# A change to a kernel

A Trainium2 kernel in raw Bass. Each change is traced through the code before it is run; then its result is given, and at the end why.

## The inputs

From the reference program:

~~~python
D_MODEL = 1024
BATCH = 1
SEQ = 256
DEPTH = 2
RMS_EPS = 1e-6
Q_BLOCK = 128
NEG_INF = -1e30
T5_BUCKETS = 32
T5_MAX_EXACT = T5_BUCKETS // 2
T5_MAX_DISTANCE = 1024
DIFF_HEADS = 4
DIFF_HEAD_DIM = 64
DIFF_QK_WIDTH = DIFF_HEADS * 2 * DIFF_HEAD_DIM
DIFF_V_WIDTH = DIFF_HEADS * 2 * DIFF_HEAD_DIM
MOBA_HEADS = 4
MOBA_HEAD_DIM = 128
MOBA_BLOCK = 256
MOBA_TOPK = 3
MOBA_Q_CHUNK = 32
MOBA_WIDTH = MOBA_HEADS * MOBA_HEAD_DIM
MLA_HEADS = 8
MLA_Q_RANK = 256
MLA_KV_RANK = 128
MLA_NOPE_DIM = 64
MLA_ROPE_DIM = 32
MLA_V_DIM = 64
MLA_WIDTH = MLA_HEADS * MLA_V_DIM
ROPE_THETA = 10000.0
N_BRANCH = 3
BRANCH_WIDTH = 512
N_BIAS_HEADS = DIFF_HEADS + MOBA_HEADS
D_FF = 4 * D_MODEL
IN_SPLITS = (DIFF_QK_WIDTH, DIFF_QK_WIDTH, DIFF_V_WIDTH,
             MOBA_WIDTH, MOBA_WIDTH, MOBA_WIDTH,
             MLA_Q_RANK, MLA_KV_RANK, MLA_ROPE_DIM,
             N_BRANCH * D_MODEL)
IN_OFFSETS = tuple(sum(IN_SPLITS[:i + 1]) for i in range(len(IN_SPLITS) - 1))
def setup_inputs(seed=0):
    out = dict(first_inputs(seed))
    for name, value in second_inputs(seed + 1).items():
        if name != "x":
            out[name + "_2"] = value
    return out
def setup_inputs(seed=0):
    import zlib
    import numpy as np
    out = dict(_drawn_inputs(seed))
    spreads = {}
    factors = {'mla_q_norm': 6.193,
     'mla_kv_norm': 3.008,
     'dn_a_log_2': 5.673,
     'dn_norm_2': 64.0,
     'rk_w2_2': 8.0,
     'rk_a0_2': 4.594,
     'rk_k_k_2': 24.247,
     'rk_k_a_2': 9.051,
     'rk_ln_w_2': 64.0,
     'rk_ln_b_2': 64.0,
     'hy_conv_b_2': 8.0,
     'hy_ffn_b1_2': 7.375,
     'hy_ffn_b2_2': 5.408,
     'hy_ffn_b3_2': 5.146,
     'hy_ffn_freq_2': 8.0,
     'hy_deltas_2': 5.603,
     'ple_norm_2': 4.477,
     'ln_g_2': 4.058,
     'ln_b_2': 3.922}
    for name, (base, spread) in spreads.items():
        noise = np.random.default_rng([zlib.crc32(name.encode()), seed]).standard_normal(out[name].shape)
        drawn = base * np.exp(spread * noise) if base else spread * noise
        out[name] = jnp.asarray(drawn.astype(out[name].dtype))
    for name, factor in factors.items():
        out[name] = (out[name] * factor).astype(out[name].dtype)
    return out
~~~

## The kernel

This version passes the check below. Parts that the changes do not touch are left out, as marked.

~~~python
import math
import numpy as np
import concourse.bass as bass
from concourse import mybir
from concourse.alu_op_type import AluOpType as ALU
FP32 = mybir.dt.float32
FP32R = mybir.dt.float32r
INT32 = mybir.dt.int32
ACT = mybir.ActivationFunctionType
AX = mybir.AxisListType
P = 128
S = 256
TT = S // P
D = 1024
# ... lines 15 to 22 left out
Q_RANK, KV_RANK, NOPE, ROPE, VDIM = 256, 128, 64, 32, 64
# ... lines 24 to 53 left out
def const_tables():
# ... lines 55 to 85 left out
    inv = np.power(f32(10000.0), -np.arange(ROPE // 2, dtype=f32) * f32(2.0) / f32(ROPE)).astype(f32)
    out["inv_freq"] = np.repeat(inv[None, :], P, 0)
# ... lines 88 to 121 left out
    for which, tables in sets.items():
# ... lines 123 to 135 left out
class Signal:
    def __init__(self, counts, nc, name, step=1):
        self.counts, self.name, self.sem, self.step, self.n = counts, name, nc.alloc_semaphore(name), step, 0
# ... lines 139 to 151 left out
    def wait_ge(self, *events):
        for event in events:
            name, value = (self.name, self.n) if event is self else self.counts.value(event)
            if value > self.passed.get(name, 0):
                self.passed[name] = value
                self.engine.wait_ge(self.counts.signals[name].sem, value)
# ... lines 158 to 166 left out
class Kernel:
# ... lines 168 to 171 left out
        self.A = Engine(counts, nc, "scalar_done", nc.scalar)
# ... lines 173 to 219 left out
    def claim(self, *use, bank=None, warm=0):
# ... lines 221 to 227 left out
        for _ in range(warm):
# ... lines 229 to 258 left out
        before = [q for q in range(p % SLOTS, p, SLOTS) if self.pieces[q] is not None]
# ... lines 260 to 274 left out
        p, nc, A = self.cut_high, self.nc, self.A
# ... lines 276 to 298 left out
    def low_up_to(self, name):
        while self.cut_low <= self.piece[name]:
            self.low_of_next()
# ... lines 302 to 311 left out
    def pair(self, use, piece, xT, ready, kt=KT, bank=None, warm=0):
        T = self.T
        b = self.claim(*use, bank=bank, warm=warm)
# ... lines 315 to 342 left out
    def token_tile(self, use, pieces, t, xT, n, ready, last):
        T = self.T
        for half in range(len(pieces)):
            parts = pieces[half]
            b, k0, kt = self.claim(*use, half, t), 0, sum(m for _, m in parts)
            for name, m in parts:
# ... lines 349 to 356 left out
                elif last:
# ... lines 358 to 362 left out
    def turn_tensor(self, use, src, tiles, ready, t=None, reverse=None, groups=None, warm=0):
        nc, T = self.nc, self.T
        for t in range(TT) if t is None else [t]:
            for g in groups or range(0, tiles, 4):
                b = self.claim(*use, t, g, warm=0 if g else warm)
# ... lines 368 to 377 left out
        nc, A = self.nc, self.A
# ... lines 379 to 400 left out
        nc, A = self.nc, self.A
# ... lines 402 to 423 left out
        nc, A = self.nc, self.A
# ... lines 425 to 488 left out
def first_pieces(k):
# ... lines 490 to 497 left out
    for l in range(DEPTH):
        wi, wo, wu, wd = w_in[:, l], w_out[:, l], w_up[:, l], w_down[:, l]
        for at, n in enumerate(PROJECTIONS[l]):
# ... lines 501 to 507 left out
            elif n == 4:
# ... lines 509 to 526 left out
    small, rows = k.small_loaded, k.rows_loaded
# ... lines 528 to 566 left out
def first_tensor(k, f):
    nc, T, table = k.nc, k.T, k.table
    for l in range(DEPTH):
# ... lines 570 to 573 left out
        for t in range(TT):
            turn_normed_tensor(k, f, ("mlp", l), t, warm=10 * t)
        mlp_tensor(k, f, l)
def turn_normed_tensor(k, f, tag, t, warm=0):
    k.turn_tensor(("normed", *tag), split(f.flat_junk, TT, D), KT, lambda t, g: [("normed_by", *tag, t, g // 4)], t, warm=warm)
def by_tiles_tensor(k, f, name, ready, between=None):
    T = k.T
    for t in range(TT):
        b = k.claim(*name, t, warm=6 if between and t == 0 else 0)
        for j, (part, m) in enumerate(k.halves_of(name)):
            if between and (t, j) == (0, 1):
                between()
# ... lines 586 to 591 left out
            elif t == 1:
# ... lines 593 to 608 left out
def projections_tensor(k, f, l):
    nc, T = k.nc, k.T
    T.wait_ge(("tables_loaded",))
    h_ready = k.turned("normed", "mix", l)
    turn_normed_tensor(k, f, ("mix", l), 0, warm=5 * l)
    if l == 0:
        turn_normed_tensor(k, f, ("mix", l), 1)
    for at, n in enumerate(PROJECTIONS[l]):
        if l and at == 0:
            by_tiles_tensor(k, f, ("v", l, n), h_ready, lambda: turn_normed_tensor(k, f, ("mix", l), 1))
        elif n in (2, 5):
            k.token_major(("v", l, n), k.halves_of(("v", l, n)), f.hT, WB, h_ready)
        else:
            for m in range(2):
                k.pair(("qk", l, n, m), ("qk", l, n, m), f.hT, h_ready, warm=7 if l + n + m == 0 else 0)
# ... lines 624 to 629 left out
        elif n == 3:
            low_turned_tensor(k, f, l)
        elif n == 4:
# ... lines 633 to 716 left out
    for step in FILL_ORDER:
        yield from gate(k, f, l, step) if isinstance(step, int) else branch(k, f, l, *step)
def attention_tensor(k, f, l):
    nc, T, table = k.nc, k.T, k.table
    k.ring = 6
    fill = filling(gate_tensor, branch_tensor, k, f, l)
    def scores(maps, fills):
# ... lines 724 to 737 left out
        for _ in range(fills):
            next(fill, None)
# ... lines 740 to 746 left out
        rows, rot_rows = slice(64 * (h % 2), 64 * (h % 2) + 64), slice(32 * (h % 4), 32 * (h % 4) + 32)
        return [(f.knT[rows, h // 2, :], f.qnT[rows, h // 2, :]), (f.krT[rot_rows, :], f.qrT[rot_rows, h // 4, :])]
    def weighted(job):
# ... lines 750 to 757 left out
        next(fill, None)
# ... lines 759 to 765 left out
        next(fill, None)
    def heads_turned(g):
        for j in range(4):
            b = k.claim("headsT", l, g, j, warm=7 if g + j == 0 else 0)
# ... lines 770 to 773 left out
    for job, (g, h) in enumerate(JOBS):
        if g < 2:
            scores(maps_of(job), len(maps_of(job)))
        elif h % 2 == 0:
            scores(maps_of(job) + maps_of(job + 1), 1)
        else:
            next(fill, None)
# ... lines 781 to 792 left out
def mlp_tensor(k, f, l):
    nc, T = k.nc, k.T
    acc = [k.claim("mlp", l, t, half, bank=2 * t + half) for t in range(TT) for half in range(2)]
    for i in range(TURNS):
        for j in range(2):
            k.pair(("up", l, i, j), ("up", l, i, j), f.hT, k.turned("normed", "mlp", l), bank=4 + j)
# ... lines 799 to 829 left out
def first_vector(k, f):
    nc, V = k.nc, k.V
    nc.vector.memset(f.rel, 1.0).then_inc(*V("rel_ones"))
    for l in range(DEPTH):
# ... lines 834 to 846 left out
        k.turn_vector(("normed", "mlp", l), f.hT, KT, 0, [0])
        normed_vector(k, f, ("mlp", l), f.mlp_pre, 1, ("mlp_rows_loaded", l))
        k.turn_vector(("normed", "mlp", l), f.hT, KT, 0, [4])
        k.turn_vector(("normed", "mlp", l), f.hT, KT, 1)
        k.low_of_next()
        mlp_vector(k, f, l)
def first_normed_vector(k, f, tag, weight_loaded, *ready, pieces=0):
    nc, V, x = k.nc, k.V, f.x
    normed = split(f.flat_junk, TT, D)
    V.wait_ge(V, *ready)
    nc.vector.scalar_tensor_tensor(normed[:, 1, :], x[:, 1, :], 1.0, x[:, 1, :], ALU.mult, ALU.mult,
# ... lines 858 to 860 left out
    for t in range(TT):
        nc.vector.scalar_tensor_tensor(normed[:, t, :], x[:, t, :], f.stats[:, 2 + t:3 + t], f.pre, ALU.mult, ALU.mult
# ... lines 863 to 866 left out
    k.turn_vector(("normed", *tag), f.hT, KT)
# ... lines 868 to 898 left out
def projections_vector(k, f, l):
# ... lines 900 to 904 left out
    for at, n in enumerate(PROJECTIONS[l]):
# ... lines 906 to 921 left out
        elif n == 3:
            low_turned_vector(k, f, l)
        elif n == 4:
# ... lines 925 to 1018 left out
def attention_vector(k, f, l):
    nc, V, stats = k.nc, k.V, f.stats
    fill = filling(gate_vector, branch_vector, k, f, l)
# ... lines 1022 to 1039 left out
    def steps(count):
        for _ in range(count):
            next(fill, None)
# ... lines 1043 to 1130 left out
def mlp_vector(k, f, l):
# ... lines 1132 to 1144 left out
    for t in range(TT):
# ... lines 1146 to 1150 left out
        if l + 1 < DEPTH:
            if t:
                k.turn_vector(("normed", *tag), f.hT, KT, 0, [0])
            normed_vector(k, f, tag, f.pre, t, ("pre_loaded", l + 1))
    if l + 1 < DEPTH:
        k.turn_vector(("normed", *tag), f.hT, KT, 0, [4])
        k.turn_vector(("normed", *tag), f.hT, KT, 1)
def first_scalar(k, f):
    nc, A = k.nc, k.A
    for l in range(DEPTH):
# ... lines 1161 to 1168 left out
        for t in range(TT):
            weigh_scalar(k, f, ("mix", l), 1, t, ("wo", l, 1, t))
            add_normed_scalar(k, f, ("mix", l), t)
            if t:
                k.turn_scalar(("normed", "mlp", l), f.hT, KT, 0, [0])
            normed_scalar(k, f, ("mlp", l), t, ("added_to_x", "mix", l, t))
        k.turn_scalar(("normed", "mlp", l), f.hT, KT, 0, [4])
        k.turn_scalar(("normed", "mlp", l), f.hT, KT, 1)
# ... lines 1177 to 1183 left out
    nc, A = k.nc, k.A
# ... lines 1185 to 1187 left out
def first_normed_scalar(k, f, tag, *ready, pieces=0):
    nc, A = k.nc, k.A
# ... lines 1190 to 1195 left out
    k.turn_scalar(("normed", *tag), f.hT, KT)
def normed_scalar(k, f, tag, t, added):
    nc, A, stats = k.nc, k.A, f.stats
# ... lines 1199 to 1207 left out
    nc, A, stats = k.nc, k.A, f.stats
# ... lines 1209 to 1212 left out
    nc, A = k.nc, k.A
# ... lines 1214 to 1217 left out
def projections_scalar(k, f, l):
    nc, A, stats = k.nc, k.A, f.stats
# ... lines 1220 to 1223 left out
    for at, n in enumerate(PROJECTIONS[l]):
# ... lines 1225 to 1240 left out
        elif n == 3:
# ... lines 1242 to 1245 left out
        elif n == 4:
# ... lines 1247 to 1250 left out
    nc, A, stats = k.nc, k.A, f.stats
# ... lines 1252 to 1266 left out
    nc, A, stats = k.nc, k.A, f.stats
# ... lines 1268 to 1276 left out
def gate_scalar(k, f, l, n):
    nc, A = k.nc, k.A
# ... lines 1279 to 1284 left out
    elif n >= 8:
        A.wait_ge(("free", "branch", l, 0, (n - 8) // 2, 2 * (n % 2)))
    elif l:
# ... lines 1288 to 1291 left out
    nc, A = k.nc, k.A
# ... lines 1293 to 1300 left out
def attention_scalar(k, f, l):
    nc, A = k.nc, k.A
    fill = filling(gate_scalar, branch_scalar, k, f, l)
    def scores(n):
# ... lines 1305 to 1310 left out
        elif n >= 8:
            steps(1)
    def steps(count):
        for _ in range(count):
            next(fill, None)
# ... lines 1316 to 1357 left out
def mlp_scalar(k, f, l):
    nc, A = k.nc, k.A
# ... lines 1360 to 1373 left out
    for t in range(TT):
# ... lines 1375 to 1377 left out
        if l + 1 < DEPTH:
            if t:
                k.turn_scalar(("normed", "mix", l + 1), f.hT, KT, 0, [0])
            normed_scalar(k, f, ("mix", l + 1), t, ("added_to_x", "mlp", l, t))
    if l + 1 < DEPTH:
        k.turn_scalar(("normed", "mix", l + 1), f.hT, KT, 0, [4])
        k.turn_scalar(("normed", "mix", l + 1), f.hT, KT, 1)
def first_gpsimd(k, f):
    for l in range(DEPTH):
        for step in FILL_ORDER + LAST_BRANCH:
# ... lines 1388 to 1409 left out
        self.rows = take(3, D)
# ... lines 1411 to 1415 left out
def close_pieces(k, i):
    ple_w, w_out, ple_gate = (k.dram[name].rearrange("l (k p) n -> p l k n", p=P)[:, i] for name in ("ple_w", "w_out_2", "ple_gate"))
    if i == 0:
        for half in range(2):
            k.by_rows(("w_out_2", i, half), w_out, half * WB)
    else:
        for j in range(2):
            for half in range(2):
                k.rows(("w_out_2", i, half, j), w_out, j * (KT // 2), KT // 2, half * WB, WB)
# ... lines 1425 to 1444 left out
def w_out_tensor(k, i, c, t):
    pieces = [k.halves_of(("w_out_2", i, half)) for half in range(2)]
    k.token_tile(("w_out_2", i), pieces, t, c.hT, WB, k.turned("mixedT", i), t == CLOSE_ORDER[i][1])
# ... lines 1448 to 1473 left out
def joined_vector(k, i, c, t, half):
    nc, V, x = k.nc, k.V, c.x
    cut = slice(half * WB, (half + 1) * WB)
    V.wait_ge(("w_out_2", i, half, t))
    nc.vector.scalar_tensor_tensor(x[:, t, cut], x[:, t, cut], ALPHA, k.bank("w_out_2", i, half, t), ALU.mult, ALU.add,
                                   accum_out=c.stats[:, 8 + 2 * t + half:9 + 2 * t + half]).then_inc(*V("free", "w_out_2", i, half, t))
# ... lines 1480 to 1497 left out
def close_vector(k, i, c, meanwhile=None):
# ... lines 1499 to 1505 left out
    if i == 0:
# ... lines 1507 to 1511 left out
        k.low_up_to(("ple_w", i, 1))
# ... lines 1513 to 1515 left out
        k.low_up_to(("ple_gate", i, 0, 0))
        centred_vector(k, i, c, then)
        k.turn_vector(("xT", i), c.hT, KT, first)
    else:
# ... lines 1520 to 1525 left out
        k.low_up_to(("ple_w", i, 0))
# ... lines 1527 to 1529 left out
        k.low_up_to(("ple_w", i, 1))
        k.turn_vector(("xT", i), c.hT, KT, first)
        k.low_up_to(("ple_gate", i, 0, 0))
    layer_normed_vector(k, i, c, then)
    k.turn_vector(("xT", i), c.hT, KT, then)
    k.low_up_to(("ple_gate", i, 1, 0))
# ... lines 1536 to 1543 left out
    for half in range(2):
# ... lines 1545 to 1550 left out
        if half == 0:
            k.low_up_to(("ple_gate", i, 1, 1))
# ... lines 1553 to 1556 left out
    nc, A, stats = k.nc, k.A, c.stats
# ... lines 1558 to 1605 left out
        self.rows = split(rows, BLOCK, 8, BLOCK)
        self.compact, self.inner, self.terms = (split(narrow[:, j * P:(j + 1) * P], 8, BLOCK) for j in range(3))
        self.X32, self.XT32, self.NX32, self.NX64 = (split(rows[:, j * 8 * QUAD:(j + 1) * 8 * QUAD], 8, QUAD) for j in range(4))
RK_UNITS = [(d, step) for d in range(2) for step in range(TT)]
class EvenPlaces:
    def __init__(self, k, x):
# ... lines 1612 to 1626 left out
        rows, XT, masked = take(BLOCK * 8 * BLOCK), take(8, P), take(8, P)
        quads = split(k.words_at((k.words - 8 * QUAD) // 8 * 8, 8 * QUAD), 8, QUAD)
        self.U, self.work, self.rhs = take(WB), take(WB), take(WB)
        self.inverse_dn = Inverse(XT, masked, rows, quads, self.U)
# ... lines 1631 to 1641 left out
        self.AT, self.NT, self.decay = take(8, P), take(8, P), take(8, P)
# ... lines 1643 to 1677 left out
def even_pieces(k):
# ... lines 1679 to 1688 left out
    for half in range(2):
        k.hold(("w_out_2", 0, 0, half), ("o", "rk", 0, TT - 1), ("decayed", 1))
# ... lines 1691 to 1707 left out
class Filler:
    def __init__(self, *steps):
        self.steps = chain(*steps)
    def __call__(self, n=1):
        for _ in range(n):
            next(self.steps, None)
# ... lines 1714 to 1743 left out
def four_tensor(k, use, left, right, *ready, warm=0):
    nc, T = k.nc, k.T
    b = k.claim(*use, warm=warm)
    T.wait_ge(*ready)
    for h in range(4):
        ins = nc.tensor.matmul(b[:, h * P:(h + 1) * P], left(h), right(h), start=True, stop=True)
    ins.then_inc(*T(*use))
# ... lines 1751 to 1757 left out
def l2_tensor(k, e, tag, squares, sel):
# ... lines 1759 to 1762 left out
    b = k.claim("l2", *tag, warm=7 if tag == ("kk",) else 0)
# ... lines 1764 to 1771 left out
    rows = P // n
# ... lines 1773 to 1787 left out
def rows_tensor(k, e, v, tag, d, warm=0):
    nc, T = k.nc, k.T
    select = split(k.table("select"), BLOCK, P)
    for g, rows in enumerate(row_groups(d)):
        b = k.claim("rows", *tag, g, warm=0 if g else warm)
# ... lines 1793 to 1800 left out
def nx_tensor(k, v, tag, warm=0):
    nc, T = k.nc, k.T
    b = k.claim("nx", *tag, warm=warm)
    T.wait_ge(("masked", *tag), ("x", *tag))
    for u in range(8):
        ins = nc.tensor.matmul(b[:, u * QUAD:(u + 1) * QUAD], v.masked[:, u, :], v.X32[:, u, :], start=True, stop=True)
    ins.then_inc(*T("nx", *tag))
def xnx_tensor(k, v, tag, warm=0):
    nc, T = k.nc, k.T
    b = k.claim("xnx", *tag, warm=warm)
# ... lines 1811 to 1814 left out
def quads_tensor(k, v, tag, NT, d, warm=(0, 0)):
    nc, T = k.nc, k.T
    for j, (lead, then) in enumerate(quad_pairs(d)):
        b = k.claim("nx64", *tag, j, warm=0 if j else warm[0])
        T.wait_ge(("x32", *tag))
        rows, out = quad_rows(lead), quad_rows(then)
# ... lines 1821 to 1823 left out
    for j, (lead, then) in enumerate(quad_pairs(d)):
        b = k.claim("xnx64", *tag, j, warm=0 if j else warm[1])
        T.wait_ge(("free", "nx64", *tag, j), ("xt32", *tag))
        rows, out = quad_rows(then), quad_rows(lead)
# ... lines 1828 to 1833 left out
def solve_tensor(k, v, NT, tag, inv, which, rhs, U, work, width, fill, *ready, warm=(0, 2, 2)):
# ... lines 1835 to 1837 left out
    steps = ((v.XT, rhs, whole, whole, ready), (NT, U, first, then, [("solved", *tag, 0)]),
             (v.XT, work, then, then, [("solved", *tag, 1)]))
    for j, (mats, right, rows, out, wait) in enumerate(steps):
        b = k.claim("solve", *tag, j, warm=warm[j])
        T.wait_ge(("inverted", *inv), *wait)
# ... lines 1843 to 1846 left out
def even_tensor(k, e):
    nc, T, table = k.nc, k.T, k.table
    for t in range(TT):
        k.turn_tensor(("even_xT",), e.x, KT, lambda t, g: [("added_to_x", "mlp", DEPTH - 1, t, g // 4)], t, warm=3 * t)
    h_ready = k.turned("even_xT")
    for part in range(3):
        for m0 in (0, 2):
            k.pair(("conv", part, m0), ("conv", part, m0), e.hT, h_ready, warm=0 if part + m0 else 5)
    k.ring = 6
    fill = Filler(silu_tensor(k, e, "dn"), shifted_tensor(k, e))
# ... lines 1857 to 1866 left out
    fill, gate = Filler(prepared_tensor(k, e)), Filler(silu_tensor(k, e, "rk"))
# ... lines 1868 to 1874 left out
def delta_tensor(k, e, d, fill, gate=None):
    nc, T, table = k.nc, k.T, k.table
    incl, g, beta = k.inclusive(d), e.g(d), e.beta(d)
    for name, left in (("Gc", incl), ("Gsum", table("ones"))):
        b = k.claim(name, d)
        T.wait_ge(("g_ready",))
        nc.tensor.matmul(b[:, 0:8], left, g, start=True, stop=True).then_inc(*T(name, d))
    fill()
    for c in range(TT):
        four_tensor(k, ("decay", d, c), lambda h: g[:, c, h:h + 1].to_broadcast([P, P]), lambda h: incl)
    fill()
    fill(2)
    for c in range(TT):
        cut = slice(c * P, (c + 1) * P)
        for right, name in ((0, "AT"), (1, "NT")):
            four_tensor(k, (name, d, c), lambda h: e.qkvT[:, 1, h, cut], lambda h: e.qkvT[:, right, h, cut], ("l2_done", "k"))
        four_tensor(k, ("beta", d, c), lambda h: beta[:, c, h:h + 1].to_broadcast([P, P]), lambda h: table("ident"))
        if d:
            gate()
            fill()
    inv = ("dn", d)
    if d == 0:
        fill(3)
    else:
        gate()
    rows_tensor(k, e, e.inverse_dn, inv, d, warm=4 if d else 3)
# ... lines 1901 to 1908 stand in the diff
    state = lambda h: e.state[:, h * P:(h + 1) * P]
    for step in range(TT):
        c = step if d == 0 else TT - 1 - step
        cut, tag = slice(c * P, (c + 1) * P), ("dn", d, step)
        if step:
# ... lines 1914 to 1921 stand in the diff
            fill()
        else:
            four_tensor(k, ("qS", *tag), lambda h: e.qkvT[:, 0, h, cut], state)
def w_lora_tensor(k, e, d):
    nc, T = k.nc, k.T
    rows = slice(64 * d, 64 * d + 64)
    for m0 in (0, 2):
        b = k.claim("w_lora", d, m0)
        T.wait_ge(("lora_tanh",))
        for j in range(2):
            ins = nc.tensor.matmul(b[:, j * S:(j + 1) * S], e.lora[rows, 0, (m0 + j) * P:(m0 + j + 1) * P], e.loraT[rows, 0, :],
                                   start=True, stop=True)
        ins.then_inc(*T("w_lora", d, m0))
def prepared_tensor(k, e):
    nc, T, table = k.nc, k.T, k.table
    for m0 in (0, 2):
        b = k.claim("a_lora", m0)
        T.wait_ge(("shifted_done", 6))
        for j in range(2):
            ins = nc.tensor.matmul(b[:, j * S:(j + 1) * S], e.lora[0:LORA, 1, (m0 + j) * P:(m0 + j + 1) * P], e.loraT[0:LORA, 1, :],
                                   start=True, stop=True)
        ins.then_inc(*T("a_lora", m0))
    yield
    yield
    yield
    yield from l2_tensor(k, e, ("kk",), e.tmp, table("head_sel"))
    w_lora_tensor(k, e, 0)
    yield
    tokens_tensor(k, ("rk_v",), e.rkvT[:, 2], lambda n=1: None)
    yield
    b = k.claim("bonus")
    T.wait_ge(("bonus_terms",))
    for t in range(TT):
        for m in range(4):
            ins = nc.tensor.matmul(b[:, 8 * t + 2 * m:8 * t + 2 * m + 2], e.tmp[:, m, t * P:(t + 1) * P], table("head_sel"),
                                   start=True, stop=True)
    ins.then_inc(*T("bonus"))
    yield
    w_lora_tensor(k, e, 1)
    yield
    yield
    yield
    for h in range(0, RK_HEADS, 2):
        matrices_tensor(k, e, 0, range(h, h + 2))
        yield
def rwkv_tensor(k, e):
    for n in range(len(RK_UNITS) + 1):
        tag, v = ("rk", *RK_UNITS[n - 1]), e.inverse_rk[(n - 1) % 2]
# ... lines 1970 to 1976 stand in the diff
        more(6, 7)
        if n:
            quads_tensor(k, v, tag, e.M[(n - 1) % 2][:, :, 0, :], tag[1], warm=(3, 3) if n == len(RK_UNITS) else (0, 0))
            pair_sums_tensor(k, e, n - 1, "a_sums")
        if n < len(RK_UNITS):
            rows_tensor(k, e, e.inverse_rk[n % 2], ("rk", *RK_UNITS[n]), RK_UNITS[n][0], warm=4 if n == 1 else 0)
        if n:
            solved_tensor(k, e, n - 1)
def chunk(d, step):
    return step if d == 0 else TT - 1 - step
def matrices_tensor(k, e, n, heads):
    nc, T = k.nc, k.T
    d, step = RK_UNITS[n]
    c = chunk(d, step)
    cut, tag = slice(c * P, (c + 1) * P), ("rk", d, step)
    for h in heads:
        hr = slice(64 * (h % 2), 64 * (h % 2) + 64)
        b = k.claim("M", *tag, h)
        T.wait_ge(("decayed", d))
        for j, left in enumerate((e.dbT[d], e.dkT[d])):
            ins = nc.tensor.matmul(b[:, j * 2 * P:(j + 1) * 2 * P], left[hr, h // 2, cut], e.arT[d][hr, h // 2, :, cut],
                                   start=True, stop=True)
        ins.then_inc(*T("M", *tag, h))
def pair_sums_tensor(k, e, n, name):
    nc, T = k.nc, k.T
    d, step = RK_UNITS[n]
# ... lines 2003 to 2006 left out
    b = k.claim(name, *tag, warm=2 if name == "o" and step else 0)
    T.wait_ge(("M_masked", *tag), ("tokens_done", "rk_v", 0), ("tokens_done", "rk_v", 1), *([("state", "rk", d)] if step else []),
              *([("solved", *tag, 2)] if name == "o" else []))
# ... lines 2010 to 2019 left out
def second_calls(step):
    calls = iter((lambda: None, step))
    def call(n=1):
        next(calls, lambda: None)()
    return call
def solved_tensor(k, e, n):
    nc, T = k.nc, k.T
    d, step = RK_UNITS[n]
# ... lines 2028 to 2031 left out
    fill = second_calls(turn if n == len(RK_UNITS) - 1 else lambda: None)
# ... lines 2033 to 2037 left out
    if n == len(RK_UNITS) - 1:
# ... lines 2039 to 2110 left out
def substitute_vector(k, v, tag, d, between=()):
# ... lines 2112 to 2114 left out
    for g, rows in enumerate(row_groups(d)):
        V.wait_ge(("free", "rows", *tag, g))
        for j in rows if d == 0 else reversed(rows):
# ... lines 2118 to 2126 left out
            for column, step in between:
# ... lines 2128 to 2149 left out
def solve_vector(k, tag, U, n, width, fill):
# ... lines 2151 to 2154 left out
    rows = halves_in_order(tag[1])[1]
    nc.vector.tensor_tensor(U[rows], U[rows], split(k.bank("solve", *tag, 2)[:, 0:n * width], n, width)[rows], ALU.subtract
                            ).then_inc(*V("solved", *tag, 2))
# ... lines 2158 to 2182 left out
    fill = Filler(silu_vector(k), shifted_vector(k, e))
# ... lines 2184 to 2196 left out
    fill = Filler(prepared_vector(k, e))
# ... lines 2198 to 2250 left out
def delta_vector(k, e, d, fill):
# ... lines 2252 to 2264 left out
            nc.vector.tensor_scalar(decay[:, 4 * c + h, :], b[:, h * P:(h + 1) * P], Gc[:, c, h:h + 1], 0.0, ALU.subtract, ALU.min
                                    ).then_inc(*V())
        V.same("free", "decay", d, c)
    fill()
    V.wait_ge(("decay_exp", d))
    nc.vector.tensor_tensor(decay, decay, incl.unsqueeze(1).to_broadcast([P, 8, P]), ALU.mult).then_inc(*V())
    fill(2)
    for c in range(TT):
        us = slice(4 * c, 4 * c + 4)
        for name, dst in (("AT", e.AT), ("NT", NT)):
            V.wait_ge((name, d, c), V)
            nc.vector.tensor_tensor(dst[:, us], split(k.bank(name, d, c), 4, P), decay[:, us], ALU.mult).then_inc(*V("free", name, d, c))
        V.wait_ge(("beta", d, c), V)
        nc.vector.tensor_tensor(NT[:, us], NT[:, us], split(k.bank("beta", d, c), 4, P), ALU.mult).then_inc(*V("free", "beta", d, c))
        if d:
            fill()
    V.wait_ge(V)
    nc.vector.tensor_tensor(NT, NT, strict.unsqueeze(1).to_broadcast([P, 8, P]), ALU.mult).then_inc(*V())
    inv, v = ("dn", d), e.inverse_dn
    V.same("NT_made", *inv)
    if d == 0:
        fill(1)
    compact_vector(k, v, inv)
    fill(4 if d else 2)
    substitute_vector(k, v, inv, d)
# ... lines 2290 to 2296 stand in the diff
        c = step if d == 0 else TT - 1 - step
        tag = ("dn", d, step)
        vs = split(e.v_tok[:, c, :], 4, P)
        if step == 0:
            V.wait_ge(("tokens_done", "v", 1))
            nc.vector.tensor_tensor(rhs4, vs, bc(beta[:, c, :]), ALU.mult).then_inc(*V("rhs", *tag))
        else:
            V.wait_ge(("kS", *tag), ("eG", d))
            nc.vector.tensor_tensor(rhs4, split(k.bank("kS", *tag), 4, P), bc(eG[:, c, :]), ALU.mult).then_inc(*V("free", "kS", *tag))
            V.wait_ge(V)
            nc.vector.tensor_tensor(rhs4, vs, rhs4, ALU.subtract).then_inc(*V())
            V.wait_ge(V)
# ... lines 2309 to 2314 stand in the diff
            next(normed, None)
            fill.finish()
            compact_vector(k, e.inverse_rk[0], ("rk", *RK_UNITS[0]))
        o = e.o_dn[:, c, :]
        V.wait_ge(("o", *tag))
        if d == 0:
            ins = nc.vector.tensor_copy(o, k.bank("o", *tag))
        else:
            ins = nc.vector.tensor_tensor(o, o, k.bank("o", *tag), ALU.add)
        ins.then_inc(*V("free", "o", *tag))
        if step == 0:
            V.same("delta_out", d, c)
            V.wait_ge(("eG", d))
            nc.vector.tensor_tensor(work4, U4, bc(tail[:, c, :]), ALU.mult).then_inc(*V("tailed", *tag))
            fill()
# ... lines 2330 to 2336 stand in the diff
            V.wait_ge(V)
            nc.vector.tensor_tensor(o, o, e.work, ALU.add).then_inc(*V("delta_out", d, c))
def prepared_vector(k, e):
    nc, V, table = k.nc, k.V, k.table
    kkT, bT, tmp = e.kkT, e.bT, e.tmp
    V.wait_ge(("shifted_done", 6), *[("used", k.piece[("shifted", n)]) for n in (5, 6)])
    for m in range(4):
        nc.vector.tensor_scalar(kkT[:, m, :], e.rkvT[:, 1, m, :], e.k_k[:, m:m + 1], None, ALU.mult).then_inc(*V())
    yield
    for m in range(4):
        V.wait_ge(("a_made", m))
        nc.vector.tensor_scalar(tmp[:, m, :], bT[:, m, :], -1.0, e.k_a[:, m:m + 1], ALU.add, ALU.mult).then_inc(*V())
    yield
    V.wait_ge(V)
    nc.vector.scalar_tensor_tensor(e.rkvT[:, 1], tmp, 1.0, e.rkvT[:, 1], ALU.add, ALU.mult).then_inc(*V())
    yield
    yield from l2_vector(k, e, ("kk",), kkT, tmp, table("head_sel"), 1.0, V)
    V.wait_ge(V)
    nc.vector.tensor_tensor(bT, bT, kkT, ALU.mult).then_inc(*V())
    yield
    for m in range(4):
        nc.vector.scalar_tensor_tensor(tmp[:, m, :], e.rkvT[:, 0, m, :], e.r_k[:, m:m + 1], e.rkvT[:, 1, m, :], ALU.mult, ALU.mult
                                       ).then_inc(*V())
    V.same("bonus_terms")
    yield
    gate_delta_vector(k, e, 1)
    tokens_vector(k, ("rk_v",), e.v_rk, lambda n=1: None)
    yield
    w_sums_vector(k, e, 0)
    gate_delta_vector(k, e, 0)
    V.wait_ge(("bonus",))
    nc.vector.tensor_copy(e.bonus, split(k.bank("bonus")[:, 0:16], TT, 8)).then_inc(*V("free", "bonus"))
    yield from rwkv_decay_vector(k, e, 0)
    yield
    w_sums_vector(k, e, 1)
    yield
    yield
    for h in range(0, RK_HEADS, 2):
        masked_vector(k, e, 0, range(h, h + 2))
        yield
def rwkv_vector(k, e):
    nc, V = k.nc, k.V
    no_fill = lambda n=1: None
    decay = rwkv_decay_vector(k, e, 1)
    delta = normed_delta_vector(k, e, 0)
    more_of_delta = lambda: next(delta, None)
    normed = [normed_heads_vector(k, e, t) for t in range(TT)]
    for n in range(len(RK_UNITS) + 1):
# ... lines 2385 to 2392 stand in the diff
            masked_vector(k, e, n, range(6, RK_HEADS))
# ... lines 2394 to 2399 stand in the diff
            V.same("rhs", *tag)
        solved = lambda: solve_vector(k, tag, split(e.U, 8, 64), 8, 64, no_fill)
        if n < len(RK_UNITS):
            level_mask_vector(k, e.inverse_rk[n % 2], ("rk", *RK_UNITS[n]), e.M[n % 2][:, :, 0, :], RK_UNITS[n][0])
            substitute_vector(k, e.inverse_rk[n % 2], ("rk", *RK_UNITS[n]), RK_UNITS[n][0],
                              [(11, solved)] if n else [(1, more_of_delta), (8, more_of_delta)])
            if n == 0:
                more_of_delta()
                for _ in decay:
                    pass
        else:
            for _ in normed[1]:
                pass
            solve_vector(k, tag, split(e.U, 8, 64), 8, 64, second_calls(lambda: k.turn_vector(("mixedT", 0), e.close.hT, KT, 1)))
# ... lines 2414 to 2421 stand in the diff
def normed_heads_vector(k, e, t):
    nc, V, stats = k.nc, k.V, e.stats
    o = e.o_rk[:, t, :]
    square = e.db_tok
    o8, w8 = split(o, 8, 64), split(square, 8, 64)
    mean, var, st = stats[:, 64:72], stats[:, 72:80], stats[:, 80:88]
    bc = lambda a: a.unsqueeze(2).to_broadcast([P, 8, 64])
    V.wait_ge(V)
    nc.vector.tensor_reduce(mean, o8, AX.X, ALU.add).then_inc(*V())
    V.wait_ge(V)
    nc.vector.tensor_scalar(mean, mean, 1.0 / 64, None, ALU.mult).then_inc(*V())
    V.wait_ge(V)
    nc.vector.tensor_tensor(o8, o8, bc(mean), ALU.subtract).then_inc(*V())
    V.wait_ge(V, ("new_state", "rk", 1, 0))
    nc.vector.tensor_tensor(square, o, o, ALU.mult).then_inc(*V())
    V.wait_ge(V)
    nc.vector.tensor_reduce(var, w8, AX.X, ALU.add).then_inc(*V())
    V.wait_ge(V)
    nc.vector.tensor_scalar(st, var, 1.0 / 64, EPS_GN, ALU.mult, ALU.add).then_inc(*V("variance", "o_rk", t))
    yield
    V.wait_ge(("deviation", "o_rk", t))
    nc.vector.reciprocal(st, st).then_inc(*V())
    V.wait_ge(V)
    nc.vector.tensor_tensor(o8, o8, bc(st), ALU.mult).then_inc(*V())
    V.wait_ge(V)
# ... lines 2447 to 2471 left out
    rows = e.arT[d][:, :, 0, :]
# ... lines 2473 to 2479 left out
    rows = e.arT[d][:, :, 1, :]
    nc.vector.tensor_tensor(rows, rows, e.rkvT[:, 0], ALU.mult).then_inc(*V("decayed", d))
def masked_vector(k, e, n, heads):
    nc, V = k.nc, k.V
    tag, d = ("rk", *RK_UNITS[n]), RK_UNITS[n][0]
    if n < 2:
        V.wait_ge(V)
    else:
        V.wait_ge(("o", "rk", *RK_UNITS[n - 2]))
# ... lines 2489 to 2495 left out
def summed_vector(k, e, n):
    nc, V = k.nc, k.V
    d, step = RK_UNITS[n]
# ... lines 2499 to 2515 left out
    nc, A = k.nc, k.A
# ... lines 2517 to 2525 left out
    nc, A = k.nc, k.A
# ... lines 2527 to 2531 left out
        part, m0, b = n // 2, 2 * (n % 2), split(k.bank("shifted", n), 2, S)
        nc.scalar.activation(e.raw[n % 2][:, :, 2:2 + S], b, ACT.Copy).then_inc(*A())
        if n == 0:
            A.wait_ge(("mu_made",))
        for j in range(2):
            rows, f = P if part < 3 or j == 0 else LORA, 4 * part + m0 + j
            y = (e.rkvT[:, part, m0 + j, :] if part < 3 else e.loraT[:, j, :])[0:rows, :]
            nc.scalar.activation(y, b[0:rows, j, :], ACT.Copy, scale=e.mu_c[0:rows, f:f + 1]
                                 ).then_inc(*A(*(("free", "shifted", n) if j else ())))
        yield
def l2_scalar(k, e, tag, n):
    nc, A = k.nc, k.A
    sums = e.stats[:, 88:88 + TT * 4 * n]
    yield
    yield
    A.wait_ge(("l2_variance", *tag))
    nc.scalar.activation(sums, sums, ACT.Sqrt).then_inc(*A("l2_deviation", *tag))
    yield
def tokens_scalar(k, tag, dst, fill):
    nc, A = k.nc, k.A
    A.wait_ge(("tokens", *tag, 1))
    nc.scalar.activation(dst[:, 1, :], k.bank("tokens", *tag, 1), ACT.Copy).then_inc(*A("free", "tokens", *tag, 1))
    A.same("tokens_done", *tag, 1)
    fill()
# ... lines 2556 to 2562 stand in the diff
    nc, A = k.nc, k.A
    A.wait_ge(("NT_made", *tag))
    for q in range(4):
        rows = quad_rows(q)
        nc.scalar.activation(v.quads[rows], NT[rows, :, rows], ACT.Copy).then_inc(*A())
    A.same("quads", *tag)
def nx_scalar(k, v, tag):
    nc, A = k.nc, k.A
    A.wait_ge(("nx", *tag))
    nc.scalar.activation(v.NX32, split(k.bank("nx", *tag)[:, 0:8 * QUAD], 8, QUAD), ACT.Copy).then_inc(*A("free", "nx", *tag))
def inverted_scalar(k, v, tag, d, between=lambda: None):
    nc, A = k.nc, k.A
    for j, (lead, then) in enumerate(quad_pairs(d)):
        rows = quad_rows(then)
# ... lines 2577 to 2587 stand in the diff
        nc.scalar.activation(v.XT[rows, :, quad_rows(then)], split(k.bank("xnx64", *tag, j)[rows, 0:8 * QUAD], 8, QUAD), ACT.Copy,
                             scale=-1.0).then_inc(*A("free", "xnx64", *tag, j))
    A.same("inverted", *tag)
def normed_delta_scalar(k, e, t):
    nc, A = k.nc, k.A
    A.wait_ge(("delta_out", 1, t))
    for h in range(4):
        cut = slice(h * P, (h + 1) * P)
        nc.scalar.activation(e.squares[:, cut], e.o_dn[:, t, cut], ACT.Square, accum_out=e.stats[:, 4 * t + h:4 * t + h + 1]).then_inc(*A())
    A.same("delta_squares", t)
    yield
    k.rstd_scalar(("o_dn", t), e.stats[:, 8 + 4 * t:12 + 4 * t])
    yield
    A.wait_ge(("delta_scale", t))
    for h in range(4):
        cut = slice(h * P, (h + 1) * P)
        nc.scalar.activation(e.o_dn[:, t, cut], e.o_dn[:, t, cut], ACT.Copy, scale=e.stats[:, 8 + 4 * t + h:9 + 4 * t + h]).then_inc(*A())
    A.same("delta_scaled", t)
def solve_scalar(k, tag, U, work, n, width, fill):
    nc, A = k.nc, k.A
    for j, dst, rows in ((0, U, slice(0, P)), (1, work, halves_in_order(tag[1])[1])):
        A.wait_ge(("solve", *tag, j))
        nc.scalar.activation(dst[rows], split(k.bank("solve", *tag, j)[:, 0:n * width], n, width)[rows], ACT.Copy
                             ).then_inc(*A("solved", *tag, j))
        A.same("free", "solve", *tag, j)
# ... lines 2613 to 2615 left out
    nc, A, table = k.nc, k.A, k.table
# ... lines 2617 to 2641 left out
    fill = Filler(silu_scalar(k, e, "dn", e.silu_dn), shifted_scalar(k, e))
# ... lines 2643 to 2663 left out
    fill = Filler(prepared_scalar(k, e, second))
# ... lines 2665 to 2668 left out
def delta_scalar(k, e, d, fill):
    nc, A = k.nc, k.A
    Gc, tail, eG = (e.dn_column(j) for j in (5, 6, 7))
    U4, work4 = (split(a, 4, P) for a in (e.U, e.work))
# ... lines 2673 to 2680 left out
    if d == 0:
        fill(1)
        quads_scalar(k, e.inverse_dn, ("dn", d), e.NT)
        fill(2)
    else:
        fill(2)
        quads_scalar(k, e.inverse_dn, ("dn", d), e.NT)
    rows_scalar(k, e.inverse_dn, ("dn", d), d)
# ... lines 2689 to 2692 left out
    nx_scalar(k, e.inverse_dn, ("dn", d))
    inverted_scalar(k, e.inverse_dn, ("dn", d), d)
    for step in range(TT):
        c, tag = step if d == 0 else TT - 1 - step, ("dn", d, step)
        if d and step:
            next(normed, None)
        fill()
        solve_scalar(k, tag, U4, work4, 4, P, fill)
        if step == 0:
# ... lines 2702 to 2705 left out
            if d:
                normed = normed_delta_scalar(k, e, c)
                next(normed)
            fill()
            if d:
                next(normed)
def prepared_scalar(k, e, second):
    nc, A = k.nc, k.A
# ... lines 2714 to 2728 left out
    next(second)
def rwkv_scalar(k, e, decay):
    nc, A = k.nc, k.A
    no_fill = lambda n=1: None
    for n in range(len(RK_UNITS) + 1):
        tag, v = ("rk", *RK_UNITS[n - 1]), e.inverse_rk[(n - 1) % 2]
        quads = lambda: quads_scalar(k, e.inverse_rk[n % 2], ("rk", *RK_UNITS[n]), e.M[n % 2][:, :, 0, :])
        if n:
            nx_scalar(k, v, tag)
            if n == len(RK_UNITS):
                k.rstd_scalar(("o_rk", 1), e.stats[:, 80:88])
            inverted_scalar(k, v, tag, tag[1], quads if n < len(RK_UNITS) else lambda: None)
# ... lines 2741 to 2743 left out
        next(delta, None)
        if n < len(RK_UNITS):
            rows_scalar(k, e.inverse_rk[n % 2], ("rk", *RK_UNITS[n]), RK_UNITS[n][0])
# ... lines 2747 to 2750 left out
        if n:
            turn = second_calls(lambda: k.turn_scalar(("mixedT", 0), e.close.hT, KT, 1)) if n == len(RK_UNITS) else no_fill
# ... lines 2753 to 2757 left out
        if n == len(RK_UNITS) - 1:
            k.high_up_to(("w_out_2", 0, 0, 1))
        elif n == len(RK_UNITS):
            k.high_up_to(("w_out_2", 0, 1, 1))
    k.rstd_scalar(("o_rk", 0), e.stats[:, 80:88])
def decay_scalar(k, e, d):
    nc, A = k.nc, k.A
# ... lines 2765 to 2795 left out
def even_gpsimd(k, e):
    for d in range(2):
        level_gpsimd(k, e.inverse_dn, ("dn", d), e.NT, d)
# ... lines 2799 to 2845 left out
def odd_sync(k, o):
    nc, SP, dram, small, rows = k.nc, k.SP, k.dram, k.small_loaded, k.rows_loaded
# ... lines 2848 to 2852 left out
    for n in range(HY_ORDER):
# ... lines 2854 to 2858 left out
        k.load_beyond(("hy", 1, 3) if n == 0 else ("w_out_2", 1, 1, 0))
# ... lines 2860 to 2864 left out
def odd_tensor(k, o):
# ... lines 2866 to 2869 left out
    for n, (i, m) in enumerate(HY_PIECES):
# ... lines 2871 to 2877 left out
        elif n in (6, 7):
            filter_tensor(k, o, 0, 1, n - 6)
        elif n == 8:
            sums_tensor(k, o, 0, 0)
        elif n == 9:
            norm_tensor(k, o, 0, 0)
        elif n == 10:
# ... lines 2885 to 2914 left out
    banks = [[k.claim("w_out_2", 1, half, t) for t in range(TT)] for half in range(2)]
# ... lines 2916 to 2922 left out
def odd_w_out_tensor(k, o, banks, j):
    T, ready, m = k.T, k.turned("mixedT", 1), KT // 2
    for half, t in ((0, 0), (1, 0), (0, 1), (1, 1)) if j else ((0, 0), (0, 1), (1, 0), (1, 1)):
        p, w = k.weights(("w_out_2", 1, half, j), m, WB)
# ... lines 2927 to 2930 left out
        if j:
            ins.then_inc(*T("w_out_2", 1, half, t))
            if t:
                T.same("used", p)
        elif t:
# ... lines 2936 to 2998 left out
        for which, tile in parts:
# ... lines 3000 to 3003 left out
def odd_vector(k, o):
# ... lines 3005 to 3012 left out
    for n, (i, m) in enumerate(HY_PIECES):
# ... lines 3014 to 3019 left out
        elif n in (6, 7):
# ... lines 3021 to 3023 left out
        elif n == 8:
            sums_vector(k, o, 0, 0)
        elif n == 9:
            differ_vector(k, o, 0, 0)
            pass_by_vector(k, o, 0, 0)
        elif n == 10:
# ... lines 3030 to 3058 left out
    k.low_up_to(("w_out_2", 1, 0, 0))
    gate_tokens_vector(k, o, 1, 0)
    k.turn_vector(("mixedT", 1), o.hT, KT, None, [0])
    k.low_up_to(("w_out_2", 1, 1, 0))
    product_vector(k, o, 1, 1)
    k.low_up_to(("w_out_2", 1, 0, 1))
# ... lines 3065 to 3067 left out
    k.low_up_to(("w_out_2", 1, 1, 1))
# ... lines 3069 to 3177 left out
def odd_scalar(k, o):
    nc, A = k.nc, k.A
# ... lines 3180 to 3185 left out
    for n, (i, m) in enumerate(HY_PIECES):
# ... lines 3187 to 3204 left out
        elif n == 5:
            for f in range(2):
                decay_of_filter_scalar(k, o, 0, 1, f)
        elif n == 6:
# ... lines 3209 to 3235 left out
    k.high_up_to(("w_out_2", 1, 0, 0))
    spectrum_scalar(k, o, 1, 1, SPECTRUM[:3])
    k.high_up_to(("w_out_2", 1, 1, 0))
# ... lines 3239 to 3241 left out
    k.high_up_to(("w_out_2", 1, 0, 1))
# ... lines 3243 to 3245 left out
    k.high_up_to(("w_out_2", 1, 1, 1))
# ... lines 3247 to 3249 left out
    nc, A = k.nc, k.A
# ... lines 3251 to 3254 left out
    nc, A = k.nc, k.A
# ... lines 3256 to 3260 left out
    nc, A = k.nc, k.A
# ... lines 3262 to 3269 left out
def mag_scalar(k, o, n, hf):
    nc, A = k.nc, k.A
# ... lines 3272 to 3274 left out
    elif n and hf == 0:
# ... lines 3276 to 3278 left out
    nc, A = k.nc, k.A
# ... lines 3280 to 3283 left out
    nc, A = k.nc, k.A
# ... lines 3285 to 3290 left out
    nc, A = k.nc, k.A
# ... lines 3292 to 3337 left out
def lay_out(inputs):
    a = {name: np.asarray(v) for name, v in inputs.items()}
    out = {f"tables_{which}": np.concatenate(list(t.values()), 1) for which, t in const_tables().items()}
    for name in ("x", "rel_bias", "w_in", "w_branch", "w_out", "w_up", "w_down", "norm_mix_pre", "norm_mlp_pre", "norm_mix_post", "norm_mlp_post", "w_out_2"):
# ... lines 3342 to 3381 left out
~~~

## The check

Each version is built for the chip and then run in the instruction-level simulator with its race detector on. The run must end, and the outputs must be finite and agree with the reference within bounds. A version can fail by a data race, a semaphore race, a deadlock, NaN or inf, wrong values, a read of memory that it has not written, or a refusal by the build. The simulator fills memory that was never written with NaN and refuses most reads of bytes that still belong to an earlier tile.

## Change 1, to the kernel above

~~~diff
--- before.py
+++ after.py
@@ -1901,8 +1901,9 @@
     fill(4)
     if d:
         gate.finish()
+    nx_tensor(k, e.inverse_dn, inv, warm=30 if d else 5)
+    if d:
         k.ring = 8
-    nx_tensor(k, e.inverse_dn, inv, warm=11 if d else 5)
     xnx_tensor(k, e.inverse_dn, inv, warm=2)
     quads_tensor(k, e.inverse_dn, inv, e.NT, d, warm=(3, 3))
     rhs4, U4, work4 = (split(a, 4, P) for a in (e.rhs, e.U, e.work))
@@ -1914,8 +1915,8 @@
             four_tensor(k, ("kS", *tag), lambda h: e.qkvT[:, 1, h, cut], state, ("state", "dn", d))
         fill()
         solve_tensor(k, e.inverse_dn, e.NT, tag, inv, range(4 * c, 4 * c + 4), rhs4, U4, work4, P, fill, ("rhs", *tag),
-                     warm=((0, 0, 0), (3, 2, 0), (7, 2, 2))[step + 1 if d else 0])
-        four_tensor(k, ("o", *tag), lambda h: e.AT[:, 4 * c + h, :], lambda h: U4[:, h, :], ("solved", *tag, 2), warm=2 if d and step else 0)
+                     warm=(((0, 0, 0), (12, 3, 3)), ((3, 2, 0), (14, 2, 2)))[d][step])
+        four_tensor(k, ("o", *tag), lambda h: e.AT[:, 4 * c + h, :], lambda h: U4[:, h, :], ("solved", *tag, 2), warm=(4, 3, 0, 2)[2 * d + step])
         if step == 0:
             fill()
             four_tensor(k, ("kU", *tag), lambda h: e.k_tok[:, c, h * P:(h + 1) * P], lambda h: work4[:, h, :], ("tailed", *tag))
@@ -1970,7 +1971,7 @@
         more = (lambda *heads: matrices_tensor(k, e, n, heads)) if 0 < n < len(RK_UNITS) else lambda *heads: None
         more(0, 1, 2, 3)
         if n:
-            nx_tensor(k, v, tag, warm=16 if n == 1 else 0)
+            nx_tensor(k, v, tag, warm=32 if n == 1 else 0)
         more(4, 5)
         if n:
             xnx_tensor(k, v, tag, warm=2 if n == len(RK_UNITS) else 0)
@@ -2290,7 +2291,7 @@
     fill(2)
     level_vector(k, v, inv)
     if d == 0:
-        fill(3)
+        fill(2)
     bc = lambda col: col.unsqueeze(2).to_broadcast([P, 4, P])
     rhs4, U4, work4 = (split(a, 4, P) for a in (e.rhs, e.U, e.work))
     for step in range(TT):
@@ -2309,6 +2310,8 @@
             nc.vector.tensor_tensor(rhs4, rhs4, bc(beta[:, c, :]), ALU.mult).then_inc(*V("rhs", *tag))
             if d:
                 next(normed)
+            else:
+                fill()
         fill()
         solve_vector(k, tag, U4, 4, P, fill)
         if d and step:
@@ -2330,7 +2333,7 @@
             if d:
                 normed = normed_delta_vector(k, e, c)
                 next(normed)
-            fill()
+                fill()
         else:
             V.wait_ge(("qS", *tag))
             nc.vector.tensor_tensor(work4, split(k.bank("qS", *tag), 4, P), bc(eG[:, c, :]), ALU.mult).then_inc(*V("free", "qS", *tag))
@@ -2385,8 +2388,6 @@
         tag, v = ("rk", *RK_UNITS[n - 1]), e.inverse_rk[(n - 1) % 2]
         if 0 < n < len(RK_UNITS):
             masked_vector(k, e, n, range(0, 6))
-        elif n:
-            next(normed[1])
         if n:
             level_vector(k, v, tag)
         if 0 < n < len(RK_UNITS):
@@ -2394,6 +2395,8 @@
             compact_vector(k, e.inverse_rk[n % 2], ("rk", *RK_UNITS[n]))
         elif n:
             next(normed[1])
+            next(normed[1])
+            k.low_up_to(("w_out_2", 0, 0, 1))
         if n:
             V.wait_ge(("a_sums", *tag))
             nc.vector.tensor_copy(e.rhs, k.bank("a_sums", *tag)).then_inc(*V("free", "a_sums", *tag))
@@ -2414,8 +2417,6 @@
             k.low_up_to(("w_out_2", 0, 1, 1))
         if n:
             summed_vector(k, e, n - 1)
-        if n == len(RK_UNITS) - 1:
-            k.low_up_to(("w_out_2", 0, 0, 1))
     for t in (1, 0):
         for _ in normed[t]:
             pass
@@ -2556,7 +2557,7 @@
 def rows_scalar(k, v, tag, d):
     nc, A = k.nc, k.A
     for g, rows in enumerate(row_groups(d)):
-        A.wait_ge(("rows", *tag, g))
+        A.wait_ge(("rows", *tag, g), *([] if g else [A]))
         nc.scalar.activation(v.rows[:, rows[0]:rows[0] + 4].rearrange("p k u c -> p (k u c)"), k.bank("rows", *tag, g), ACT.Copy
                              ).then_inc(*A("free", "rows", *tag, g))
 def quads_scalar(k, v, tag, NT):
@@ -2577,11 +2578,11 @@
         A.wait_ge(("nx64", *tag, j))
         nc.scalar.activation(v.NX64[rows], split(k.bank("nx64", *tag, j)[rows, 0:8 * QUAD], 8, QUAD), ACT.Copy
                              ).then_inc(*A("free", "nx64", *tag, j))
+    between()
     A.wait_ge(("xt32", *tag))
     for q in range(4):
         rows = quad_rows(q)
         nc.scalar.activation(v.XT[rows, :, rows], v.XT32[rows], ACT.Copy).then_inc(*A())
-    between()
     for j, (lead, then) in enumerate(quad_pairs(d)):
         rows = quad_rows(lead)
         A.wait_ge(("xnx64", *tag, j))
~~~

### Trace

**Step 1. The hunks.**
- H1, `delta_tensor`: `k.ring = 8` moves below `nx_tensor`; `warm` 11 becomes 30 for d=1. Touches the bank of `("nx","dn",1)`.
- H2: new `warm` tuples for `solve_tensor` and the "o" `four_tensor`.
- H3, `rwkv_tensor`: `warm` 16 becomes 32 at n=1.
- H4 to H6, `delta_vector`: for d=0, `fill(3)` becomes `fill(2)`, a `fill()` is added after `rhs` at step 1, and the last `fill()` of step 0 is kept for d=1 only.
- H7 to H9, `rwkv_vector`: one `next(normed[1])` moves below `level_vector` at n=4; `low_up_to(("w_out_2",0,0,1))` moves from the end of n=3 into n=4.
- H10, `rows_scalar`: group 0 also waits on `A`.
- H11, `inverted_scalar`: `between()` moves above the wait on `xt32`.

**Step 2. The warm indices (H2, H3).** `warm[d][step]` yields (0,0,0), (12,3,3), (3,2,0), (14,2,2); each is indexed by j = 0..2. `(4,3,0,2)[2*d+step]` takes indices 0 to 3. All are in range. The body of `for _ in range(warm)` in `claim` is left out, so the bank that warm-up matmuls write is not known. The new non-zero values fall on d=0: the solve at step 1 and both "o" claims.

**Step 3. The ring (H1).** For d=1 the claim `("nx","dn",1)` is now made with `k.ring` at 6, as it is for d=0; `xnx` is the first claim under ring 8. Can the claimed bank still have a reader? `k.claim` is the place where the earlier user's `"free"` event would be awaited, and those lines (221 to 227) are left out. The printed readers, `nx_scalar` and `rows_scalar`, still signal `("free","nx",…)` and `("free","rows",…)` on their copies. Banks are looked up by name through `k.bank("nx", *tag)`, so both sides agree on the bank.

**Step 4. Counting vector fills for d=0 (H4 to H6).** Let s be the steps of `fill` consumed after `level_vector` is issued, with one `fill()` after `tailed` and an unseen number m inside each `solve_vector`.
- Old: `fill(3)`, so s+3; step 0 `fill()` s+4; solve s+4+m; after `tailed` s+5+m; end of step 0 s+6+m; step 1 `rhs`; `fill()` s+7+m.
- New: s+2; s+3; s+3+m; s+4+m; no end fill; step 1 `rhs`; added fill s+5+m; `fill()` s+6+m.

So d=0 now consumes one step fewer: −1 +1 −1. For d=1 the count is unchanged, since the `fill()` under `if d:` still runs. Filler steps therefore run one or two slots later on VectorE, and one step later on entry to d=1 if the filler carries over.

**Step 5. Can a later filler step deadlock?** A cycle needs another engine to wait, directly or through others, for a filler step of VectorE that is now queued behind a VectorE wait on later work of that engine. TensorE's fill positions are untouched. The d=0 fillers on TensorE are `silu_tensor` and `shifted_tensor` (line 1856), whose bodies are left out, as are `silu_vector` and `shifted_vector`. For `prepared_vector` the printed couplings include `("bonus_terms",)`, awaited by `prepared_tensor`, and `("free","bonus")`. Which fill call reaches them depends on lines left out, the fills inside `solve_vector` among them; `fill = Filler(prepared_vector(k, e))` at 2197 builds a new filler, and `fill.finish()` drains it at d=1, step 1. The printed lines show no cycle. The step dropped for d=0 is lost only if lines 2184 to 2196 do not drain the first filler; that cannot be read.

**Step 6. `normed[1]` at n=4 (H7, H8).** The new order on VectorE is `level_vector`, first `next` (statistics, ending in `V("variance","o_rk",1)`), second `next` (waits `("deviation","o_rk",1)`).
ScalarE at n=4 runs `nx_scalar`, then `k.rstd_scalar(("o_rk",1), …)`, then `inverted_scalar`. Question: does `level_vector` need anything behind `rstd_scalar`? It now precedes the variance on VectorE while ScalarE stands at `rstd_scalar`.
`inverted_scalar` waits on `nx64`, `xt32` and `xnx64`. `quads_tensor` waits on `("x32",*tag)` before `nx64` and on `("xt32",*tag)` before `xnx64`; these are inputs to that stage. `xnx` is issued before `quads_tensor` and follows `nx_scalar`, which ScalarE passes before `rstd_scalar`. The body of `level_vector` is left out, but in `delta_vector` it is issued before `rhs` and `solve_vector`, and by the order nx, xnx, quads it sits ahead of `nx64`. The chain is nx, `nx_scalar`, xnx, `level_vector`, variance, `rstd_scalar`, deviation, which is linear. TensorE's `xnx64` waits for `("free","nx64")`, behind `rstd_scalar`, which the variance releases without help from TensorE's later work: its only outside wait is `("new_state","rk",1,0)` from n=3.

**Step 7. Data in that move.** The first segment opens with `V.wait_ge(V)` and writes `e.db_tok` after the `new_state` wait; both travel with it. The second segment waits on the deviation before `reciprocal(st, st)`. The segment count before the `a_sums` wait stays two.

**Step 8. `low_up_to` (H8, H9).** The cut of pieces up to `("w_out_2",0,0,1)` is issued later. It is monotone through `self.cut_low`, so nothing is cut twice. ScalarE issues `high_up_to(("w_out_2",0,0,1))` at the end of n=3, before n=4, so its part is already queued. In `rwkv_tensor` the printed n=4 work before the `a_sums` claim uses no weight piece, so TensorE does not wait for the delayed cut there. The later `low_up_to(("w_out_2",0,1,1))` still follows it.

**Step 9. `between()` (H11).** For n=1..3 it is `quads_scalar` on unit n: it waits `("NT_made",*tag_n)`, reads `e.M[n%2]`, writes `v.quads` of `inverse_rk[n%2]`. On VectorE, `masked_vector(n, range(6,8))` and `compact_vector` come after `level_vector`. So `NT_made` of unit n may now delay the XT32 copies of unit n−1. Is there a cycle? `M` heads 6,7 are issued by `more(6, 7)` before `quads_tensor`, so they need nothing from the XT copies.
What order is lost? Before, `quads_scalar` followed `A.wait_ge(("xt32",*tag))`. Now it follows only the `nx64` waits, and `nx64` follows `T.wait_ge(("x32",*tag))`. If the two `inverse_rk` objects share `quads`, the last reader of unit n−1's `quads` must be done; their construction and `level_mask_vector` are left out. For n ≥ 1 `level_mask_vector(n−1)` and `substitute_vector(n−1)` precede `level_vector` on VectorE, so the `x32` wait covers them.

**Step 10. The new wait (H10).** `rows` aliases `X32`, `XT32`, `NX32`, `NX64` within one `Inverse`. In `delta`, and wherever `rows` is shared, `rows_scalar` overwrites bytes that the XT32 copies read. Formerly `quads_scalar` was issued between them; now its own waits come earlier. `A.wait_ge(…, A)` at g=0 waits for ScalarE's own count `self.n`, covering every earlier ScalarE instruction, the XT32 reads included. It waits only on issued work of the same engine and cannot block.

**Step 11. Weighing.** No printed line shows a certain fault. Possible ones, all resting on omitted lines, rank thus: a race from warm-up matmuls or the ring change on a PSUM bank; a race on `quads` from the earlier `between()`; a deadlock from the shifted d=0 fills. The riskiest visible access is the write of `v.rows` over `XT32` in `rows_scalar`, closed by `A.wait_ge(("rows", *tag, g), *([] if g else [A]))`. The version is expected to pass.

Verdict before the run: it passes the check (chance of passing: 66 in 100).

### Result

The version passed the check.

## Why change 1 passed

A near version failed with a data race:

~~~text
RaceCondition: Single-core race (core 0)
WRITE(place66_116) without proper synchronization with prior op READ(place66_116) which is Activation instruction #853, but this WRITE is only synchronized with Activation instructions through #852.
Prior Instruction I-13351 : ACT Activation out=[dt.float32@place67_117_set:[[1024, 32], [128, 8], [1, 32]]] in=[dt.float32@place66_116_set+256:[[2048, 32], [1, 256]], 0, 1, 0] func=ActivationFunctionType.Copy  update:S[scalar_done]++1
[cut]
~~~

From that version to this one:

~~~diff
--- before.py
+++ after.py
@@ -2558,5 +2558,5 @@
     nc, A = k.nc, k.A
     for g, rows in enumerate(row_groups(d)):
-        A.wait_ge(("rows", *tag, g))
+        A.wait_ge(("rows", *tag, g), *([] if g else [A]))
         nc.scalar.activation(v.rows[:, rows[0]:rows[0] + 4].rearrange("p k u c -> p (k u c)"), k.bank("rows", *tag, g), ACT.Copy
                              ).then_inc(*A("free", "rows", *tag, g))
~~~

The weak place is `rows_scalar`. In `Inverse`, `X32`, `XT32`, `NX32` and `NX64` are views of the same `rows` storage that `rows_scalar` overwrites. `inverted_scalar` reads `v.XT32[rows]` in four ScalarE copies.

In the near version's message, instruction #853 reads 32 partitions by 256 words at offset 256 of `place66_116`. That fits `XT32` (j = 1, 8·32 = 256 words, taking `QUAD` as 32). The later write to `place66_116` was synchronized only through #852. The writer is cut from the message. The one line that differs is the wait in `rows_scalar`, so the write is one of its copies or is issued behind them. In `rwkv_scalar` the reader uses `inverse_rk[(n - 1) % 2]` and `rows_scalar` uses `inverse_rk[n % 2]`, so the two must share `rows`; their construction is left out.

The message shows it: here the write needs a wait or an explicit drain that covers the earlier read, even on the same engine. The Trainium skill's "VectorE: DVE Perf Modes" measures stale data for a same-engine read-after-write. It does not measure this write-after-read, so the effect on a chip is not run.

In the old kernel, `between()` stood after the XT32 copies. Its wait on `NT_made` was not the cover: the passing version waits on `NT_made` before the copies, so that event cannot depend on them. The cover was likely its signal `A.same("quads", *tag)`, whose ScalarE count then included the copies and reached `("rows", *tag, g)` through lines that are left out. The message fits this: #853 has no partition offset, so it is the copy for q = 0, and #852 just before it would be the last copy of `quads_scalar`. Moving `between()` above the copies removed that cover.

The line `A.wait_ge(("rows", *tag, g), *([] if g else [A]))` restores it. At g = 0 ScalarE waits for its own count `self.n`, which includes all four XT32 copies. Later groups are issued behind that wait.

The trace in hindsight. Step 10 decided it: it named the write of `v.rows` over `XT32` and the wait on `A` that closes it, which matches the near version's message.

Step 10 is off in one point: it puts the lost order on the waits of `quads_scalar`, which did not cover the copies, and in `delta_scalar` `quads_scalar` did not move. Step 2 is true for the values that were zero before; the values that were already non-zero and rose are `nx_tensor` from 11 to 30 at d=1 and from 16 to 32 at n=1, and the d=1 step 1 solve from 7 to 14.

Steps 3, 5, 6 and 9 rested on left-out lines (`claim`, the fillers, `level_vector`, the `quads` readers). The pass settles those doubts for the simulator: no bank race, no `quads` race, no deadlock, no lost fill step.

To carry over. When a step with its own waits and signals is moved earlier in an engine's stream, check which later writes relied on them to cover reads of aliased storage. For such a write-after-read the race detector requires a wait or an explicit drain even when both instructions are on the same engine.
